# A change to a kernel

A Trainium2 kernel in raw Bass. Each change is traced through the code before it is run; then its result is given, and at the end why.

## The inputs

From the reference program:

~~~python
D_MODEL = 1024
BATCH = 1
SEQ = 256
DEPTH = 2
CTX_LEN = 256
GRID_W = 64
N_HEADS = 8
HEAD_DIM = 64
ATT_W = N_HEADS * HEAD_DIM
WIN_ROWS = 8
WIN_COLS = 16
HY_W = 512
HY_ORDER = 2
HY_SHORT = 3
HY_EMB = 33
HY_BANDS = (HY_EMB - 1) // 2
HY_FILT = 64
HY_DECAY_TARGET = 1e-2
HY_FAST_PCT = 0.3
HY_SLOW_PCT = 1.5
HY_MAX_DECAY = math.log(HY_DECAY_TARGET) / HY_FAST_PCT
HY_MIN_DECAY = math.log(HY_DECAY_TARGET) / HY_SLOW_PCT
HY_DECAY_SHIFT = 0.05
PROJ_W = 3 * ATT_W + 3 * HY_W + 2 * D_MODEL
D_FF = 2816
N_EXPERTS = 8
TOP_K = 2
N_DENSE = (DEPTH + 1) // 2
N_MOE = DEPTH // 2
N_MOD = 6
EPS = 1e-6
kernel_name = "hybrid_na_hyena_moe_dit_block"
_drawn_inputs = setup_inputs
def setup_inputs(seed: int = 0) -> dict:
    key = jax.random.key(seed)
    ks = jax.random.split(key, 32)
    f32 = jnp.float32
    def nrm(k, shape, s):
        return s * jax.random.normal(k, shape, f32)
    D = D_MODEL
    return {
        'x': nrm(ks[0], (BATCH, SEQ, D), 1.0),
        'c': nrm(ks[1], (BATCH, D), 1.0),
        'ctx': nrm(ks[2], (BATCH, CTX_LEN, D), 1.0),
        'c_ctx': nrm(ks[3], (D,), 1.0),
        'w_mod': nrm(ks[4], (DEPTH, D, N_MOD * D), 0.5 * D ** -0.5),
        'b_mod': nrm(ks[5], (DEPTH, N_MOD * D), 0.02),
        'norm1_g': 1.0 + nrm(ks[6], (DEPTH, D), 0.02),
        'norm2_g': 1.0 + nrm(ks[7], (DEPTH, D), 0.02),
        'w_in': nrm(ks[8], (DEPTH, D, PROJ_W), D ** -0.5),
        'rpb': nrm(ks[9], (DEPTH, N_HEADS, 2 * WIN_ROWS - 1, 2 * WIN_COLS - 1), 0.1),
        'hy_conv_w': nrm(ks[10], (DEPTH, HY_SHORT, 3 * HY_W), HY_SHORT ** -0.5),
        'hy_conv_b': nrm(ks[11], (DEPTH, 3 * HY_W), 0.02),
        'hy_w1': nrm(ks[12], (DEPTH, HY_EMB, HY_FILT), HY_EMB ** -0.5),
        'hy_b1': nrm(ks[13], (DEPTH, HY_FILT), 0.1),
        'hy_w2': nrm(ks[14], (DEPTH, HY_FILT, HY_FILT), HY_FILT ** -0.5),
        'hy_b2': nrm(ks[15], (DEPTH, HY_FILT), 0.1),
        'hy_w3': nrm(ks[16], (DEPTH, HY_FILT, HY_ORDER * HY_W), 0.05 * HY_FILT ** -0.5),
        'hy_freq': 1.0 + nrm(ks[17], (DEPTH, 2, HY_FILT), 0.02),
        'hy_bias': nrm(ks[18], (DEPTH, HY_ORDER, HY_W), 0.5),
        'w_pa': nrm(ks[19], (DEPTH, ATT_W, D), ATT_W ** -0.5),
        'w_pb': nrm(ks[20], (DEPTH, HY_W, D), HY_W ** -0.5),
        'w_o': nrm(ks[21], (DEPTH, D, D), D ** -0.5),
        'ffn_w1': nrm(ks[22], (N_DENSE, D, D_FF), D ** -0.5),
        'ffn_w3': nrm(ks[23], (N_DENSE, D, D_FF), D ** -0.5),
        'ffn_w2': nrm(ks[24], (N_DENSE, D_FF, D), D_FF ** -0.5),
        'moe_router': nrm(ks[25], (N_MOE, D, N_EXPERTS), D ** -0.5),
        'moe_w1': nrm(ks[26], (N_MOE, N_EXPERTS, D, D_FF), D ** -0.5),
        'moe_w3': nrm(ks[27], (N_MOE, N_EXPERTS, D, D_FF), D ** -0.5),
        'moe_w2': nrm(ks[28], (N_MOE, N_EXPERTS, D_FF, D), D_FF ** -0.5),
        'final_g': 1.0 + nrm(ks[29], (D,), 0.02),
    }
def setup_inputs(seed=0):
    import zlib
    import numpy as np
    out = dict(_drawn_inputs(seed))
    spreads = {}
    factors = {'norm1_g': 6.966,
     'norm2_g': 15.917,
     'rpb': 48.185,
     'hy_conv_b': 8.0,
     'hy_b1': 3.435,
     'hy_b2': 2.899,
     'hy_freq': 8.0,
     'final_g': 8.87}
    for name, (base, spread) in spreads.items():
        noise = np.random.default_rng([zlib.crc32(name.encode()), seed]).standard_normal(out[name].shape)
        drawn = base * np.exp(spread * noise) if base else spread * noise
        out[name] = __import__('jax').numpy.asarray(drawn.astype(out[name].dtype))
    for name, factor in factors.items():
        out[name] = (out[name] * factor).astype(out[name].dtype)
    return out
~~~

## The kernel

This version passes the check below. Parts that the changes do not touch are left out, as marked.

~~~python
import math
from contextlib import ExitStack
import numpy as np
import concourse.bass as bass
from concourse import mybir
F32 = mybir.dt.float32
R32 = mybir.dt.float32r
U32 = mybir.dt.uint32
ALU = mybir.AluOpType
ACT = mybir.ActivationFunctionType
AX = mybir.AxisListType.X
P = 128
D = 1024
DK = D // P
L = 256
TOK = 2 * L
PROJ = 5120
ATT_W, HY_W = 512, 512
OFF_U, OFF_GA, OFF_GB = 1536, 3072, 4096
HEADS, HD = 8, 64
GRID, WIN = 64, 16
RPB_R, RPB_C = 15, 31
FF = 2816
FK = FF // P
NE = 8
BLK = 256
NB = FF // BLK
NFFT = 384
BINS = 96
# ... lines 30 to 41 left out
MOD_U, U_U, QKV_U, MERGE_U, WO_U, UP_U, DOWN_U = 24, 6, 6, 12, 4, 22, 16
MRING = 4
MCH = 48
MTRIPS = MOD_U // MRING
MODB, MTB = 4, 5
SHIFT1, SCALE1, GATE1, SHIFT2, SCALE2, GATE2 = range(6)
# ... lines 48 to 54 left out
    base, n = [{}, {}], 0
# ... lines 56 to 59 left out
        for name, count in stages:
# ... lines 61 to 63 left out
def build(nc, t, out):
    base, n_units = unit_bases()
    top = ExitStack()
    with top:
        def sem(name):
            return top.enter_context(nc.semaphore(name))
        def sb(stack, name, shape, dt=F32):
            return stack.enter_context(nc.sbuf_tensor(name, shape, dt))
        X = sb(top, "x_residual", [P, DK, TOK])
        small = sb(top, "small_inputs", [P, N_SMALL])
        def part_of(name, spec=None, **sizes):
# ... lines 75 to 78 left out
        ident = part_of("ident")
        flip = part_of("flip")
        bmod = part_of("b_mod")
        g1 = part_of("norm1_g", "p (l k) -> p l k", l=2)
# ... lines 83 to 91 left out
        mod = sb(top, "modulation", [P, 2 * MCH, 2])
        na1 = sb(top, "norm1_scale", [P, DK, 2])
        na2 = sb(top, "norm2_scale", [P, DK, 2])
        rs = sb(top, "rms", [P, TOK])
        mrow = rs[:, 0:BLK]
        sq = sb(top, "squares", [P, 2, TOK])
        act1 = sb(top, "filter_act", [P, L])
        PS = top.enter_context(nc.psum_tensor("psum", [P, 8, 512], F32))
        st = ExitStack()
        raw = sb(st, "raw_units", [P, 2, 2048])
        WH = sb(st, "units_hi", [P, 2, 2048], R32)
        WL = sb(st, "units_lo", [P, 2, 2048], R32)
        m1 = ExitStack()
        mring = sb(m1, "mod_units", [P, MRING, 2048])
        m1.close()
        HH = sb(st, "h_hi", [P, DK, TOK], R32)
        HL = sb(st, "h_lo", [P, DK, TOK], R32)
        def place(name, kb, shape, dt=F32):
            with ExitStack() as here:
                if kb:
                    sb(here, "gap_" + name, [P, int(kb * 256)])
                return sb(here, name, shape, dt)
        spec = place("filter_spectra", 0, [BINS, 2, 5, HY_W])
        dftf = place("dft_forward", 20, [P, 2, 4 * BINS])
        dfti = place("dft_inverse", 23, [BINS, 4, L])
        UV = place("hyena_v", 27, [P, 4, TOK])
        UX = [place("hyena_x1", 35, [P, 4, TOK]), place("hyena_x2", 43, [P, 4, TOK])]
        mlp = place("filter_mlp", 35, [P, N_MLP])
        arg = place("sine_argument", 37, [P, 2, L])
        turns = place("sine_turns", 39, [P, L])
        part = place("sine_part", 40, [P, L])
        act0 = place("filter_act0", 41, [P, L])
# ... lines 124 to 130 stand in the diff
        VT = place("tokens_major", 51, [P, 2, HY_W])
        Y = place("product_spectrum", 59, [BINS, 4, HY_W])
        pt = place("product_terms", 75, [BINS, 2, HY_W])
# ... lines 134 to 138 left out
        bias = place("att_bias", 59, [P, HEADS, 6 * GRID])
        mask = place("att_mask", 71, [P, 6 * GRID])
        S = place("scores", 73, [P, 2, TOK])
# ... lines 142 to 152 left out
        MDH = place("mid_hi", 0, [P, FK, TOK], R32)
        MDL = place("mid_lo", 44, [P, FK, TOK], R32)
# ... lines 155 to 166 left out
        mo_h = sb(mt, "moe_h", [P, DK, L])
# ... lines 168 to 190 left out
        tri = sb(mo, "before", [P, P])
# ... lines 192 to 194 left out
        x_in = sem("x_in")
        mlp_in, tap_in, dft_in = sem("mlp_in"), sem("tap_in"), sem("dft_in")
# ... lines 197 to 200 left out
        unit_done = sem("unit_done")
        evac = sem("evac")
        dve_chain = sem("dve_chain")
# ... lines 204 to 209 stand in the diff
        setup_done = sem("setup_done")
        f_pe, f_po, f_ac, f_dv = (sem("f_" + s) for s in ("pe", "po", "ac", "dv"))
        n_sq, n_pe, n_rt = sem("n_sq"), sem("n_pe"), sem("n_rt")
        n_t, n_hi, n_lo = sem("n_t"), sem("n_hi"), sem("n_lo")
# ... lines 214 to 217 left out
        a_on, a_ot, a_hi, a_lo = (sem("a_" + s) for s in ("on", "ot", "hi", "lo"))
        a_flip, a_bias = sem("a_flip"), sem("a_bias")
        m_sig, m_sum, m_hi, m_lo = (sem("m_" + s) for s in ("sig", "sum", "hi", "lo"))
        up_silu, up_mid, up_hi, up_lo = (sem("up_" + s) for s in ("silu", "mid", "hi", "lo"))
# ... lines 222 to 233 left out
        def mslot(l, i, n):
            if l or i == 0:
                return mring[:, n, :]
            if n < MRING - 1:
                return mslots[n][:]
            return mslot1[:] if i == 1 else mslot2[:]
        evb, n = [{}, {}], 0
# ... lines 241 to 246 left out
        norm_c0 = [0, 0, 0, L, L]
        items_before = [0, 16, 32, 48, 56]
        block = top.enter_context(nc.Block())
        @block.sync
        def _(sp):
            def load(u, s, dst, src):
                sp.dma_start(dst, src).then_inc(raw_in[s], 16)
            def free(u):
                if not isinstance(u, int) or u >= 2:
                    sp.wait_ge(lo_done, u - 1)
            def unit(w, u):
# ... lines 258 to 281 stand in the diff
                    with sp.Fori(0, U_U // 2) as i:
                        for s in range(2):
                            free(b["u"] + 2 * i + s)
                            load(0, s, raw[:, s, :], unit(t["w_in"][l], 2 * i + (OFF_U // BLK + s)))
# ... lines 286 to 299 left out
                if l == 0:
                    with sp.Fori(0, NB) as i:
                        for s, w in enumerate(("ffn_w1", "ffn_w3")):
                            free(b["up"] + 2 * i + s)
                            load(0, s, raw[:, s, :], unit(t[w], i))
                    def down_loads(i):
# ... lines 306 to 321 stand in the diff
                with sp.Fori(0, NE) as e:
                    E0 = g * NE + e
                    for j, (kind, b) in enumerate(ORDER):
                        sp.wait_ge(e_lo, NU + NU * E0 + slot_before(j, RAW) + 1)
                        src = unit((t["moe_w1"], t["moe_w3"], t["moe_w2"])[kind], e * NB + b)
                        sp.dma_start(eraw[:, j % RAW, :], src).then_inc(e_in[j % RAW], 16)
            experts(0)
            sp.wait_ge(flag_ready, 1)
            with sp.If(sp.value_load(overi[0:1, 0:1], min_val=0, max_val=1) == 1):
                experts(1)
            sp.wait_ge(o_ready, DK)
            sp.dma_start(out.rearrange("(k p) t -> p k t", p=P), X[:, :, L:TOK]).then_inc(out_done, 16)
            sp.wait_ge(out_done, 16)
        @block.gpsimd
        def _(pool):
            def load(dst, src, s):
                pool.dma_start(dst, src).then_inc(s, 16)
# ... lines 339 to 352 stand in the diff
            def sine_argument(j):
                pool.wait_ge(f_ac, 2 * j + 1)
                a = arg[:, j, :]
                link(TS(a, a, mlp[:, FB_AT + 2 * j + 1:FB_AT + 2 * j + 2], None, ALU.mult))
# ... lines 357 to 363 left out
                sine_argument(j)
            for l in range(2):
                if l == 1:
# ... lines 367 to 374 stand in the diff
                rp = t["rpb"]
                for h in range(HEADS):
                    for half in range(2):
                        first = ((l * HEADS + h) * RPB_R + 5 - half) * RPB_C + WIN - GRID
                        src = bass.AP(rp.tensor, first, [[1, GRID], [RPB_C, 6], [1, GRID]])
                        load(bias[half * GRID:(half + 1) * GRID, h, :].rearrange("p (r c) -> p r c", r=6), src, bias_in)
            pool.wait_ge(unit_done, n_units)
# ... lines 382 to 384 left out
        def _(act):
            A = nc.scalar.activation
            def hi(u, s, half):
                act.wait_ge(raw_in[s], 16 * half + 16)
                if not isinstance(u, int) or u >= 2:
                    act.wait_ge(unit_done, u - 1)
                A(WH[:, s, :], raw[:, s, :], ACT.Copy).then_inc(hi_done, 1)
            def ahead(b, n, s):
                u = b + n + 2
                half = (u - s) // 2 if isinstance(u, int) else None
                hi(u, s, half)
# ... lines 396 to 439 stand in the diff
            att_n = att_q = 0
            for l in range(2):
# ... lines 442 to 454 stand in the diff
                    act.wait_ge(unit_done, b["u"] + n + 1)
                    for j in range(2):
                        m = 2 * n + j
                        A((UV, *UX)[m // 4][:, m % 4, c0:TOK], PS[:, 2 * (n % 2) + j, c0:TOK], ACT.Identity,
                          bias=cb[:, l, m:m + 1], scale=cw[:, l, 1, m:m + 1]).then_inc(c_ac, 1)
# ... lines 460 to 495 left out
                mb = 4 * l
                if l == 0:
                    act.nop().then_inc(m_sig, 1)
                with act.Fori(0, 2) as i:
                    for n in range(6):
                        pair, kind = n // 3, n % 3
                        ahead_loop(b["merge"], i, 6, n)
                        act.wait_ge(unit_done, b["merge"] + 6 * i + n + 1)
                        if kind < 2:
                            act.wait_ge(m_lo, mb + 2 * i + pair + 1)
                            dst = sga if kind == 0 else sgb
                            A(dst[:, :, c0:TOK], PS[:, 2 * kind:2 * kind + 2, c0:TOK], ACT.Sigmoid).then_inc(m_sig, 1)
# ... lines 508 to 517 stand in the diff
                    with act.Fori(0, NB) as i:
                        ahead_loop(b["up"], i, 2, 0)
                        act.wait_ge(unit_done, b["up"] + 2 * i + 1)
                        act.wait_ge(up_lo, i + 1)
                        A(sq[:, :, :], PS[:, 0:2, :], ACT.Silu).then_inc(up_silu, 1)
# ... lines 523 to 531 stand in the diff
                    norm_hi(3, SHIFT2, RH)
            for c in range(2):
                act.wait_ge(r_mask, c + 1)
                A(gt[:, c, 1:2], gt[:, c, 0:1], ACT.Exp).then_inc(r_ev, 1)
            for c in range(2):
                for hf in range(2):
                    act.wait_ge(h_tr, 2 * c + hf + 1)
                    A(mo_ht[:, c, hf * 512:(hf + 1) * 512], PS[:, 2 * c + hf, :], ACT.Copy).then_inc(h_ev, 1)
# ... lines 540 to 584 left out
                expert(NE - 1, True)
                act.wait_ge(sc_ev, 4 + 4 * NE * (g + 1))
            experts(0)
# ... lines 588 to 594 stand in the diff
            TT, TS, STT = V_.tensor_tensor, V_.tensor_scalar, V_.scalar_tensor_tensor
            chain = Chain(dve, dve_chain)
            link = chain.link
            def lo(u, s):
                dve.wait_ge(hi_done, u + 1)
                TT(WL[:, s, :], raw[:, s, :], WH[:, s, :].bitcast(F32), ALU.subtract).then_inc(lo_done, 1)
            def mod_row(l, i):
                dve.wait_ge(md_pe, MOD_U * l + MRING * i + MRING)
                V_.tensor_copy(mrow, PS[:, MODB, 0:BLK]).then_inc(md_row, 1)
            def mod_out(l, i):
                dve.wait_ge(md_tr, MTRIPS * l + i + 1)
                m = bass.ds(MCH * l + 2 * MRING * i, 2 * MRING)
                turned = PS[:, MTB, 0:BLK].rearrange("p (j n x) -> p n j x", j=2, n=MRING)[:, :, :, 0:2]
                TT(mod[:, m, :].rearrange("p (n j) s -> p n j s", j=2), turned,
                   bmod[:, m].rearrange("p (n j) -> p n j", j=2).unsqueeze(3).to_broadcast([P, MRING, 2, 2]),
                   ALU.add).then_inc(md_out, 1)
# ... lines 611 to 622 stand in the diff
                    k, s = todo[j]
                    it = first + j
                    dve.wait_ge(n_hi, it + 1 if q < 3 else first + 2 * (j + 1))
                    dst = slice(0, L) if q == 3 else slice(s * L, (s + 1) * L)
                    STT(hl[:, k, dst], sq[:, it % 2, 0:L], mod[:, mb + k, s:s + 1],
                        hh[:, k, dst].bitcast(F32), ALU.add, ALU.subtract).then_inc(n_lo, 1)
                for j, (k, s) in enumerate(todo):
                    it = first + j
                    if j >= 2:
                        dve.wait_ge(n_lo, it - 1)
                    STT(sq[:, it % 2, 0:L], X[:, k, s * L:(s + 1) * L], scale[:, k, s:s + 1],
# ... lines 634 to 641 stand in the diff
            V_.memset(eps[:], EPS).then_inc(setup_done, 1)
            dve.sem_inc(evac, 2)
            dve.wait_ge(setup_done, 3)
            conv_items = conv_c = 0
            att_n = att_q = 0
            for l in range(2):
                b = base[l]
                c0 = 0 if l == 0 else L
                ns = 2 - l
                def decayed(l):
                    dve.wait_ge(f_pe, 11 * l + 3)
# ... lines 653 to 659 stand in the diff
                        link(STT(scale[:, :, s], mod[:, MCH * l + which * DK:MCH * l + (which + 1) * DK, s], 1.0,
# ... lines 661 to 674 stand in the diff
                    for j in range(2):
                        m = 2 * n + j
# ... lines 677 to 680 left out
                        link(STT(row[:, sl, 1:L], pv[:, sl, 0:L - 1], cw[:, l, 0, m:m + 1],
                                 row[:, sl, 1:L], ALU.mult, ALU.add))
                        last = STT(row[:, sl, 0:L - 1], pv[:, sl, 1:L], cw[:, l, 2, m:m + 1],
# ... lines 684 to 690 stand in the diff
                dve.wait_ge(evac, evb[l]["qkv"])
                for o in range(2):
                    for s in range(l, 2):
# ... lines 694 to 711 left out
                        cols = slice(s * L, (s + 1) * L)
# ... lines 713 to 771 left out
                with dve.Fori(0, 2) as i:
                    chain.enter(i, 2, 2)
                    for n in range(6):
                        pair, kind = n // 3, n % 3
                        lo(b["merge"] + 6 * i + n + 2, n % 2)
                        if kind == 2:
                            q = 4 * l + 2 * i + pair
                            dve.wait_ge(unit_done, b["merge"] + 6 * i + n + 1)
# ... lines 780 to 782 left out
                            TT(sga[:, :, c0:TOK], sga[:, :, c0:TOK], sgb[:, :, c0:TOK], ALU.add).then_inc(m_sum, 1)
                            dve.wait_ge(m_hi, q + 1)
                            mm = bass.ds(2 * (2 * i + pair), 2)
# ... lines 786 to 793 stand in the diff
                            m = 2 * n + j
                            cols = slice(s * L, (s + 1) * L)
# ... lines 796 to 801 stand in the diff
                        dve.nop().then_inc(credit, 1)
                    with dve.Fori(0, NB) as i:
                        lo(b["up"] + 2 * i + 2, 0)
                        lo(b["up"] + 2 * i + 3, 1)
                        dve.wait_ge(up_silu, i + 2)
                        dve.wait_ge(unit_done, b["up"] + 2 * i + 2)
                        TT(sq[:, :, :], sq[:, :, :], PS[:, 2:4, :], ALU.mult).then_inc(up_mid, 1)
# ... lines 809 to 832 stand in the diff
                    TT(RTL[:], router, RTH[:].bitcast(F32), ALU.subtract).then_inc(r_split, 1)
                    norm_lo(3, SHIFT2, na2, RH, RL)
            for c in range(2):
# ... lines 836 to 840 left out
                TT(gt[:, c, 0:1], tv[:, c, 1:2], tv[:, c, 0:1], ALU.subtract).then_inc(r_mask, 1)
# ... lines 842 to 932 left out
        def _(pe):
            MM, TR = nc.tensor.matmul, nc.tensor.transpose
            def mm3(o, wh, wl, xh, xl, first, last):
                MM(o, wh, xh, start=first, stop=False)
                MM(o, wh, xl, start=False, stop=False)
                return MM(o, wl, xh, start=False, stop=last)
            def ready(u):
                pe.wait_ge(lo_done, u + 1)
            def cols(s, k, j):
                a = k * BLK + j * P
                return slice(a, a + P)
            def features(s, banks, c0, xh, xl, ks=range(DK), wk=None):
                for j in range(2):
                    for n, k in enumerate(ks):
                        w = n if wk is None else wk + n
# ... lines 948 to 956 stand in the diff
                if l or i:
                    pe.wait_ge(md_row, MTRIPS * l + i)
                rows = P // MRING
# ... lines 960 to 966 stand in the diff
                            pe.wait_ge(m_in[n], 16)
                        last = MM(PS[n * rows:(n + 1) * rows, MODB, 0:BLK], svec[:, k, :],
                                  mslot(l, i, n)[:, k * BLK:(k + 1) * BLK], start=k == 0, stop=k == DK - 1)
                        if k == DK - 1:
                            last.then_inc(md_pe, 1)
            def mod_turn(l, i):
                pe.wait_ge(md_row, MTRIPS * l + i + 1)
                if l or i:
                    pe.wait_ge(md_out, MTRIPS * l + i)
# ... lines 976 to 1008 stand in the diff
            pos = mlp[0:33, POS_AT:POS_AT + L]
            for l in range(2):
                last = MM(PS[64 * l:64 * l + 64, 6, 0:L], mlp[0:33, FW1_AT + 64 * l:FW1_AT + 64 * l + 64], pos, start=True, stop=True)
# ... lines 1012 to 1042 stand in the diff
                for o in range(2):
                    for s in range(l, 2):
                        n = conv_items
# ... lines 1046 to 1130 left out
                with pe.Fori(0, 2) as i:
                    for n in range(6):
# ... lines 1133 to 1143 left out
                        last.then_inc(unit_done, 1)
                pe.wait_ge(m_lo, 4 * l + 5)
                for n in range(WO_U):
# ... lines 1147 to 1181 stand in the diff
                x_ = slice(c * P, (c + 1) * P)
                for k in range(DK):
                    MM(PS[:, c, 0:NE], RH[:, k, x_], RTH[:, k, :], start=k == 0, stop=False)
# ... lines 1185 to 1288 left out
        self.eng, self.sem, self.n, self.i, self.per = eng, sem, 0, None, 0
    def enter(self, i, per, trips):
        self.i, self.per, self.trips, self.start = i, per, trips, self.n
# ... lines 1292 to 1305 left out
    decay = np.exp(-dist[:, None] * rates[None, :]) + 0.05
# ... lines 1307 to 1379 left out
~~~

## The check

Each version is built for the chip and then run in the instruction-level simulator with its race detector on. The run must end, and the outputs must be finite and agree with the reference within bounds. A version can fail by a data race, a semaphore race, a deadlock, NaN or inf, wrong values, a read of memory that it has not written, or a refusal by the build. The simulator fills memory that was never written with NaN and refuses most reads of bytes that still belong to an earlier tile. The race detector takes semaphore waits and drains, with what follows from them, as order. Queue order serves between TensorE's matmuls and transposes, except in the row-tile case below; on another engine it does not order a compute instruction's write after an earlier compute instruction's read, whatever the distance. It also counts as data races, when nothing orders them, two engines on one PSUM bank and 32-partition quadrant, reads included; two matmuls from different row tiles of one tiling mode into one bank and quadrant; and two Pool instructions in which different Q7 cores both read or both write the same 16 partitions, the cores being counted from each operand's start partition. A wait on an engine's compute instruction covers its earlier compute instructions. Most reads of SBUF or PSUM bytes last written under another tensor's name are refused, padding included.

## Change 1, to the kernel above

~~~diff
--- before.py
+++ after.py
@@ -124,7 +124,9 @@
         decays = [place("decay0", 59, [P, 2, 2, HY_W]), place("decay1", 88, [P, 2, 2, HY_W])]
         dftks = [place("dft_filter0", 79, [P, 2, 5 * BINS]), place("dft_filter1", 96, [P, 2, 5 * BINS])]
         taps = place("filter_taps", 67, [P, 2, 2, HY_W])
+        tapss = [taps[:], decays[1][:].rearrange("p c o w -> p o c w")]
         fw3 = place("filter_w3", 75, [P, 2, HY_W])
+        fw3s = [fw3[:], mring[:, 0, 0:2 * HY_W].rearrange("p (o c) -> p o c", o=2)]
         mslots = [place("mod0_units_a", 83, [P, 2048]), place("mod0_units_b", 91, [P, 2048]),
                   place("mod0_units_c", 51, [P, 2048])]
         mslot1, mslot2 = place("mod0_units_d", 27, [P, 2048]), place("mod0_units_e", 59, [P, 2048])
@@ -204,6 +206,7 @@
         pool_chain = sem("pool_chain")
         s_ready = sem("s_ready")
         m_in = [sem(f"m_in{n_}") for n_ in range(MRING)]
+        m1_in = [sem(f"m1_in{n_}") for n_ in range(MRING)]
         m0_in = [sem(f"m0_in{n_}") for n_ in range(MRING)]
         md_pe = sem("md_pe")
         md_row, md_tr, md_out = sem("md_row"), sem("md_turn"), sem("md_out")
@@ -258,24 +261,23 @@
                 if isinstance(u, int):
                     return w[u]
                 return w[bass.ds(u, 1)].rearrange("o p c -> (o p) c")
-            def mod_load(l, i, n):
-                into = m_in if l or i == 0 else m0_in
-                sp.dma_start(mslot(l, i, n), unit(t["w_mod"][l], MRING * i + n)).then_inc(into[n], 16)
+            def mod_load(i, n):
+                into = m0_in if i else m_in
+                sp.dma_start(mslot(0, i, n), unit(t["w_mod"][0], MRING * i + n)).then_inc(into[n], 16)
             for l in range(2):
                 b = base[l]
                 if l == 0:
-                    for n in range(MRING):
-                        mod_load(0, 0, n)
+                    for i in range(2):
+                        for n in range(MRING):
+                            mod_load(i, n)
                     for s in range(2):
                         load(0, s, raw[:, s, :], unit(t["w_in"][l], OFF_U // BLK + s))
-                    for n in range(MRING):
-                        mod_load(0, 1, n)
                     for u in range(2, U_U):
                         for n in range(MRING):
                             sp.wait_ge(md_pe, MRING * (u - 1) + n + 1)
                             if u == 2 and n == MRING - 1:
                                 sp.wait_ge(f_dv, 4)
-                            mod_load(0, u, n)
+                            mod_load(u, n)
                         free(u)
                         load(0, u % 2, raw[:, u % 2, :], unit(t["w_in"][l], OFF_U // BLK + u))
                 else:
@@ -306,16 +308,8 @@
                         for s in range(2):
                             free(b["down"] + 2 * i + s)
                             load(0, s, raw[:, s, 0:11 * P], unit(t["ffn_w2"], 2 * i + s))
-                    def next_mod_loads(i):
-                        for n in range(MRING):
-                            sp.wait_ge(md_pe, MOD_U + MRING * i + n - MRING + 1)
-                            mod_load(1, i, n)
-                    down_loads(0)
-                    sp.wait_ge(unit_done, b["down"])
-                    with sp.Fori(0, MTRIPS) as i:
-                        down_loads(i + 1)
-                        next_mod_loads(i)
-                    down_loads(DK - 1)
+                    with sp.Fori(0, DK) as i:
+                        down_loads(i)
             sp.wait_ge(lo_done, n_units)
             sp.wait_ge(unit_done, n_units)
             def experts(g):
@@ -339,14 +333,12 @@
             load(mlp[:], t["mlp"], mlp_in)
             load(small[:], t["small"], consts_in)
             load(X[:], t["x_all"], x_in)
-            def tap_loads(l):
-                load(fw3[:], t["hy_w3"], tap_in)
-                if l == 0:
-                    load(decays[0][:], t["decay"], tap_in)
-                    load(dftks[0][:], t["dftk"], tap_in)
+            load(fw3s[0], t["hy_w3"], tap_in)
+            load(decays[0][:], t["decay"], tap_in)
+            load(dftks[0][:], t["dftk"], tap_in)
+            def dft_loads():
                 load(dftf[:], t["dftf"], dft_in)
                 load(dfti[:], t["dfti"], dft_in)
-            tap_loads(0)
             chain = Chain(pool, pool_chain)
             link = chain.link
             TS = nc.gpsimd.tensor_scalar
@@ -367,8 +359,16 @@
                     pool.wait_ge(evac, evb[0]["wo"] + 1)
                     load(decays[1][:], t["decay"], tap_in)
                     load(dftks[1][:], t["dftk"], tap_in)
-                    pool.wait_ge(unit_done, base[1]["u"])
-                    tap_loads(1)
+                    pool.wait_ge(unit_done, base[0]["down"])
+                    with pool.Fori(0, MTRIPS) as i:
+                        for n in range(MRING):
+                            pool.wait_ge(md_pe, MOD_U + MRING * i + n - MRING + 1)
+                            src = t["w_mod"][1][bass.ds(MRING * i + n, 1)].rearrange("o p c -> (o p) c")
+                            load(mring[:, n, :], src, m1_in[n])
+                    pool.wait_ge(md_pe, 2 * MOD_U)
+                    load(fw3s[1], t["hy_w3"], tap_in)
+                pool.wait_ge(unit_done, base[l]["u"] + 1 - l)
+                dft_loads()
                 pool.wait_ge(y_z, (4 if l == 0 else 6))
                 pool.wait_ge(y_lo, (2 if l == 0 else 3))
                 load(mask[:], t["mask"], bias_in)
@@ -396,44 +396,41 @@
             def ahead_loop(b, i, stride, n):
                 u0 = b + n + 2
                 hi(u0 + stride * i, n % 2, u0 // 2 + (stride // 2) * i)
-            def norm_roots(q):
+            def norm_square(q, k):
                 c0 = norm_c0[q]
-                if q == 0:
-                    act.wait_ge(x_in, 16)
-                elif q < 4:
-                    act.wait_ge(evac, (None, evb[0]["wo"] + WO_U, evb[0]["down"] + DK, evb[1]["wo"] + WO_U)[q])
-                for k in range(DK):
-                    if 8 * q + k >= 2:
-                        act.wait_ge(n_pe, 8 * q + k - 1)
-                    if q and k < 2:
-                        act.wait_ge(n_lo, items_before[q])
-                    A(sq[:, k % 2, c0:TOK], X[:, k, c0:TOK], ACT.Square).then_inc(n_sq, 1)
+                kreg = not isinstance(k, int)
+                if kreg or 8 * q + k >= 2:
+                    act.wait_ge(n_pe, 8 * q + k - 1)
+                slot = k % 2
+                A(sq[:, slot, c0:TOK], X[:, k, c0:TOK], ACT.Square).then_inc(n_sq, 1)
+            def norm_root(q):
+                c0 = norm_c0[q]
                 act.wait_ge(n_pe, 8 * q + 8)
                 A(rs[:, c0:TOK], PS[:, 7, c0:TOK], ACT.Sqrt, bias=eps[:, 0:1], scale=1.0 / D).then_inc(n_rt, 1)
-            def norm_hi(q, shift, hh):
+            def norm_hi(q, shift, hh, first=0, count=2 * DK):
                 mb = MCH * (q // 2) + shift * DK
                 streams = range(1 if q == 3 else 0, 2)
-                it = items_before[q]
-                for k in range(DK):
-                    for s in streams:
-                        act.wait_ge(n_t, it + 1)
-                        dst = hh[:, k, 0:L] if q == 3 else hh[:, k, s * L:(s + 1) * L]
-                        A(dst, sq[:, it % 2, 0:L], ACT.Identity,
+                todo = [(k, s) for k in range(DK) for s in streams]
+                for j in range(first, min(first + count, len(todo))):
+                    k, s = todo[j]
+                    it = items_before[q] + j
+                    act.wait_ge(n_t, it + 1)
+                    dst = hh[:, k, 0:L] if q == 3 else hh[:, k, s * L:(s + 1) * L]
+                    A(dst, sq[:, it % 2, 0:L], ACT.Identity,
+                      bias=mod[:, mb + k, s:s + 1]).then_inc(n_hi, 1)
+                    if q == 3:
+                        A(mo_h[:, k, :], sq[:, it % 2, 0:L], ACT.Identity,
                           bias=mod[:, mb + k, s:s + 1]).then_inc(n_hi, 1)
-                        if q == 3:
-                            A(mo_h[:, k, :], sq[:, it % 2, 0:L], ACT.Identity,
-                              bias=mod[:, mb + k, s:s + 1]).then_inc(n_hi, 1)
-                        it += 1
             act.wait_ge(consts_in, 16)
             act.wait_ge(setup_done, 3)
             A(svec[:, :, 0:2], cvec, ACT.Silu).then_inc(s_ready, 1)
-            def spectra_out(l):
-                for q in range(10):
-                    act.wait_ge(f_pe, 11 * l + 4 + q)
-                    A(spec[:, q // 5, q % 5, :], PS[0:BINS, q % 8, :], ACT.Copy).then_inc(f_ac, 1)
-            def filter_act(j):
+            def spectrum_out(l, q):
+                act.wait_ge(f_pe, 11 * l + 4 + q)
+                A(spec[:, q // 5, q % 5, :], PS[0:BINS, (q + 2 * l) % 8, :], ACT.Copy).then_inc(f_ac, 1)
+            def filter_arg(j):
                 act.wait_ge(f_pe, j + 1)
                 A(arg[:, j, :], PS[:, 6, 0:L], ACT.Identity, bias=mlp[:, FB_AT + 2 * j:FB_AT + 2 * j + 1]).then_inc(f_ac, 1)
+            def filter_sine(j):
                 act.wait_ge(f_po, j + 1)
                 A((act0, act1)[j][:], arg[:, j, :], ACT.Sin).then_inc(f_ac, 1)
             conv_items = 0
@@ -442,13 +439,28 @@
                 b = base[l]
                 c0 = 0 if l == 0 else L
                 if l == 0:
-                    filter_act(0)
-                    filter_act(1)
+                    filter_arg(0)
+                    filter_sine(0)
+                    filter_arg(1)
+                    act.wait_ge(x_in, 16)
+                    for k in range(DK):
+                        norm_square(0, k)
+                    norm_root(0)
+                    filter_sine(1)
                     for s in range(2):
                         hi(s, s, 0)
-                norm_roots(2 * l)
-                spectra_out(l)
-                norm_hi(2 * l, SHIFT1, HH)
+                    early = 0
+                else:
+                    for q in range(2):
+                        spectrum_out(l, q)
+                    norm_root(2)
+                    for q in range(2, 5):
+                        spectrum_out(l, q)
+                    early = 5
+                for q in range(early, 10):
+                    spectrum_out(l, q)
+                    norm_hi(2 * l, SHIFT1, HH, 2 * (q - early), 2)
+                norm_hi(2 * l, SHIFT1, HH, 2 * (10 - early))
                 for n in range(U_U):
                     u = b["u"] + n + 2
                     hi(u, n % 2, u // 2)
@@ -508,10 +520,14 @@
                         else:
                             act.wait_ge(m_sum, mb + 2 * i + pair + 2)
                             A(MH[:, bass.ds(2 * (2 * i + pair), 2), c0:TOK], sga[:, :, c0:TOK], ACT.Copy).then_inc(m_hi, 1)
+                act.wait_ge(n_lo, items_before[2 * l + 1])
                 for n in range(WO_U):
                     if l == 0 or n < 2:
                         hi(b["wo"] + n + 2, n % 2, b["wo"] // 2 + (n + 2) // 2)
-                norm_roots(2 * l + 1)
+                    act.wait_ge(evac, evb[l]["wo"] + n + 1)
+                    for k in range(2 * n, 2 * n + 2):
+                        norm_square(2 * l + 1, k)
+                norm_root(2 * l + 1)
                 if l == 0:
                     norm_hi(1, SHIFT2, HH)
                     act.nop().then_inc(up_silu, 1)
@@ -523,9 +539,13 @@
                         ahead_loop(b["up"], i, 2, 1)
                         act.wait_ge(up_mid, i + 2)
                         A(MDH[:, bass.ds(2 * i, 2), :], sq[:, :, :], ACT.Copy).then_inc(up_hi, 1)
-                    with act.Fori(0, DK) as i:
+                    act.wait_ge(up_lo, NB + 1)
+                    for m in range(DK):
                         for n in range(2):
-                            ahead_loop(b["down"], i, 2, n)
+                            u = b["down"] + 2 * m + n + 2
+                            hi(u, n, u // 2)
+                        act.wait_ge(evac, evb[0]["down"] + m + 1)
+                        norm_square(2, m)
                 else:
                     act.wait_ge(unit_done, n_units)
                     A(RTH[:], router, ACT.Copy).then_inc(r_split, 1)
@@ -588,7 +608,9 @@
             act.wait_ge(flag_ready, 1)
             with act.If(act.value_load(overi[0:1, 0:1], min_val=0, max_val=1) == 1):
                 experts(1)
-            norm_roots(4)
+            for k in range(DK):
+                norm_square(4, k)
+            norm_root(4)
         @block.vector
         def _(dve):
             V_ = nc.vector
@@ -611,12 +633,13 @@
             def mod_both(l, i):
                 mod_row(l, i)
                 mod_out(l, i)
-            def norm_lo(q, shift, scale, hh, hl, between=None):
-                mb = MCH * (q // 2) + shift * DK
+            def norm_reciprocal(q):
                 c0 = norm_c0[q]
-                streams = range(1 if q == 3 else 0, 2)
                 dve.wait_ge(n_rt, q + 1)
                 link(V_.reciprocal(rs[:, c0:TOK], rs[:, c0:TOK]))
+            def norm_lo(q, shift, scale, hh, hl):
+                mb = MCH * (q // 2) + shift * DK
+                streams = range(1 if q == 3 else 0, 2)
                 todo = [(k, s) for k in range(DK) for s in streams]
                 first = items_before[q]
                 def low(j):
@@ -634,8 +657,6 @@
                         rs[:, s * L:(s + 1) * L], ALU.mult, ALU.mult).then_inc(n_t, 1)
                     if j:
                         low(j - 1)
-                    if between:
-                        between(j)
                 low(len(todo) - 1)
             V_.memset(ones[:], 1.0).then_inc(setup_done, 1)
             V_.memset(svec[:], 0.0).then_inc(setup_done, 1)
@@ -653,7 +674,7 @@
                     dve.wait_ge(tap_in, 16 * 3 * (l + 1))
                     for o in range(2):
                         for pc in range(2):
-                            TT(taps[:, o, pc, :], PS[:, 2 * o + pc, :], decays[l][:, pc, o, :],
+                            TT(tapss[l][:, o, pc, :], PS[:, 2 * l + 2 * o + pc, :], decays[l][:, pc, o, :],
                                ALU.mult).then_inc(f_dv, 1)
                 def norm_scale(scale, which, g):
                     for s in range(2):
@@ -661,14 +682,18 @@
                                  g[:, l, :], ALU.add, ALU.mult))
                 if l == 0:
                     dve.wait_ge(consts_in, 16)
-                    for i in range(2):
-                        mod_both(0, i)
+                    norm_reciprocal(0)
+                    mod_both(0, 0)
+                    decayed(0)
+                    mod_both(0, 1)
                     for s in range(2):
                         lo(s, s)
                     dve.wait_ge(md_out, 2)
                     dve.wait_ge(x_in, 16)
-                decayed(l)
-                norm_scale(na1, SCALE1, g1)
+                    norm_scale(na1, SCALE1, g1)
+                else:
+                    norm_scale(na1, SCALE1, g1)
+                    norm_reciprocal(2)
                 norm_lo(2 * l, SHIFT1, na1, HH, HL)
                 for n in range(U_U):
                     lo(b["u"] + n + 2, n % 2)
@@ -684,7 +709,9 @@
                                    row[:, sl, 0:L - 1], ALU.mult, ALU.add)
                     last.then_inc(evac, 1)
                     if l == 0 and n < MTRIPS - 2:
-                        mod_both(0, 2 + n)
+                        mod_row(0, 2 + n)
+                    if l == 0 and 1 <= n < MTRIPS - 1:
+                        mod_out(0, 1 + n)
                 if l == 0:
                     dve.wait_ge(md_out, MTRIPS)
                 norm_scale(na2, SCALE2, g2)
@@ -786,8 +813,6 @@
                             TT(ML[:, mm, c0:TOK], sga[:, :, c0:TOK], MH[:, mm, c0:TOK].bitcast(F32), ALU.subtract).then_inc(m_lo, 1)
                     chain.exit()
                 for n in range(WO_U):
-                    if l == 0 or n < 2:
-                        lo(b["wo"] + n + 2, n % 2)
                     dve.wait_ge(unit_done, b["wo"] + n + 1)
                     for j in range(2):
                         for s in range(l, 2):
@@ -796,6 +821,9 @@
                             last = STT(X[:, m, cols], PS[:, 2 * (n % 2) + j, cols], mod[:, MCH * l + GATE1 * DK + m, s:s + 1],
                                        X[:, m, cols], ALU.mult, ALU.add)
                     last.then_inc(evac, 1)
+                    if l == 0 or n < 2:
+                        lo(b["wo"] + n + 2, n % 2)
+                norm_reciprocal(2 * l + 1)
                 if l == 0:
                     norm_lo(1, SHIFT2, na2, HH, HL)
                     for credit in (up_mid, up_lo):
@@ -809,24 +837,21 @@
                         dve.wait_ge(up_hi, i + 1)
                         TT(MDL[:, bass.ds(2 * i, 2), :], sq[:, :, :], MDH[:, bass.ds(2 * i, 2), :].bitcast(F32),
                            ALU.subtract).then_inc(up_lo, 1)
-                    def down_pair(i, mods):
-                        for mm in range(2):
-                            for s in range(2):
-                                lo(b["down"] + 4 * i + 2 * mm + s + 2, s)
-                            if mods:
-                                mod_row(1, 2 * i + mm)
-                            dve.wait_ge(unit_done, b["down"] + 4 * i + 2 * mm + 2)
-                            for s in range(2):
-                                cols = slice(s * L, (s + 1) * L)
-                                xm = X[:, bass.ds(2 * i + mm, 1), cols].rearrange("p m t -> p (m t)")
-                                last = STT(xm, PS[:, mm, cols], mod[:, bass.ds(GATE2 * DK + 2 * i + mm, 1), s],
-                                           xm, ALU.mult, ALU.add)
-                            last.then_inc(evac, 1)
-                            if mods:
-                                mod_out(1, 2 * i + mm)
-                    with dve.Fori(0, MTRIPS // 2) as i:
-                        down_pair(i, True)
-                    down_pair(MTRIPS // 2, False)
+                    for m in range(DK):
+                        lo(b["down"] + 2 * m + 2, 0)
+                        if m < MTRIPS:
+                            mod_row(1, m)
+                        if m == DK - 1:
+                            decayed(1)
+                        dve.wait_ge(unit_done, b["down"] + 2 * m + 2)
+                        for s in range(2):
+                            cols = slice(s * L, (s + 1) * L)
+                            last = STT(X[:, m, cols], PS[:, m % 2, cols], mod[:, GATE2 * DK + m, s:s + 1],
+                                       X[:, m, cols], ALU.mult, ALU.add)
+                        last.then_inc(evac, 1)
+                        lo(b["down"] + 2 * m + 3, 1)
+                        if m < MTRIPS:
+                            mod_out(1, m)
                     dve.wait_ge(md_out, 2 * MTRIPS)
                 else:
                     dve.wait_ge(r_split, 1)
@@ -948,9 +973,9 @@
                         last = mm3(PS[:, banks + j, c0:TOK], WH[:, s, cols(s, w, j)], WL[:, s, cols(s, w, j)],
                                    xh[:, k, c0:TOK], xl[:, k, c0:TOK], n == 0, n == len(ks) - 1)
                 return last
-            def norm_sums(q):
+            def norm_sums(q, ks=range(DK)):
                 c0 = norm_c0[q]
-                for k in range(DK):
+                for k in ks:
                     pe.wait_ge(n_sq, 8 * q + k + 1)
                     MM(PS[:, 7, c0:TOK], ones[:], sq[:, k % 2, c0:TOK], start=k == 0, stop=k == DK - 1).then_inc(n_pe, 1)
             def mod_units(l, i):
@@ -960,7 +985,7 @@
                 for k in range(DK):
                     for n in range(MRING):
                         if k == 0 and l:
-                            pe.wait_ge(m_in[n], 16 * (i + 2))
+                            pe.wait_ge(m1_in[n], 16 * (i + 1))
                         elif k == 0 and i:
                             pe.wait_ge(m0_in[n], 16 * i)
                         elif k == 0:
@@ -976,33 +1001,51 @@
                 for j in range(2):
                     last = TR(PS[:, MTB, j * P:(j + 1) * P], mrow[:, j * P:(j + 1) * P], ident)
                 last.then_inc(md_tr, 1)
+            def streamed(q, c0):
+                per = (items_before[q + 1] - items_before[q]) // DK
+                for k in range(DK):
+                    pe.wait_ge(n_lo, items_before[q] + per * (k + 1))
+                    for j in range(2):
+                        last = mm3(PS[:, j, c0:TOK], WH[:, 0, cols(0, k, j)], WL[:, 0, cols(0, k, j)],
+                                   HH[:, k, c0:TOK], HL[:, k, c0:TOK], k == 0, k == DK - 1)
+                return last
             def hyena_inputs(l):
                 for n in range(U_U):
                     ready(base[l]["u"] + n)
                     if n >= 2 or l:
                         pe.wait_ge(evac, evb[l]["u"] + n - 1)
-                    features(n % 2, 2 * (n % 2), L * l, HH, HL).then_inc(unit_done, 1)
+                    if n == 0:
+                        streamed(2 * l, L * l).then_inc(unit_done, 1)
+                    else:
+                        features(n % 2, 2 * (n % 2), L * l, HH, HL).then_inc(unit_done, 1)
+                    if l == 0 and 1 <= n < MTRIPS - 1:
+                        mod_turn(0, 1 + n)
                     if l == 0 and n < MTRIPS - 2:
                         mod_units(0, 2 + n)
-                        mod_turn(0, 2 + n)
                 pe.wait_ge(evac, evb[l]["qkv"])
             def filter_taps(l):
                 pe.wait_ge(tap_in, 16 * 3 * (l + 1))
                 r = slice(64 * l, 64 * l + 64)
                 for o in range(2):
                     for pc in range(2):
-                        last = MM(PS[:, 2 * o + pc, :], act1[r, pc * P:(pc + 1) * P], fw3[r, o, :],
+                        last = MM(PS[:, 2 * l + 2 * o + pc, :], act1[r, pc * P:(pc + 1) * P], fw3s[l][r, o, :],
                                   start=True, stop=True)
                 last.then_inc(f_pe, 1)
             def filter_spectra(l):
                 pe.wait_ge(f_dv, 4 * l + 4)
-                pe.wait_ge(n_rt, 2 * l + 1)
                 for q in range(10):
+                    bank = (q + 2 * l) % 8
+                    if l and q == 2:
+                        norm_sums(2, [DK - 1])
+                    if bank == 7:
+                        pe.wait_ge(n_rt, 2 * l + 1)
+                    if l and q == 6:
+                        pe.wait_ge(evac, evb[0]["down"] + DK)
                     if q >= 8:
                         pe.wait_ge(f_ac, 10 * l + 5 + q - 8)
                     o, g = q // 5, q % 5
                     for c in range(2):
-                        last = MM(PS[0:BINS, q % 8, :], dftks[l][:, c, g * BINS:(g + 1) * BINS], taps[:, o, c, :],
+                        last = MM(PS[0:BINS, bank, :], dftks[l][:, c, g * BINS:(g + 1) * BINS], tapss[l][:, o, c, :],
                                   start=c == 0, stop=c == 1)
                     last.then_inc(f_pe, 1)
             pe.wait_ge(mlp_in, 16)
@@ -1012,31 +1055,25 @@
             last.then_inc(f_pe, 1)
             pe.wait_ge(setup_done, 3)
             pe.wait_ge(s_ready, 1)
-            mod_units(0, 0)
             pe.wait_ge(f_ac, 2)
             for l in range(2):
                 r = slice(64 * l, 64 * l + 64)
                 last = MM(PS[r, 6, 0:L], mlp[r, FW2_AT:FW2_AT + 64], act0[r, :], start=True, stop=True)
             last.then_inc(f_pe, 1)
+            norm_sums(0)
+            mod_units(0, 0)
             mod_turn(0, 0)
+            pe.wait_ge(f_ac, 4)
+            filter_taps(0)
             mod_units(0, 1)
             mod_turn(0, 1)
-            pe.wait_ge(f_ac, 4)
             conv_items = 0
             att_n = att_q = 0
             for l in range(2):
                 b = base[l]
                 c0 = 0 if l == 0 else L
-                if l == 1:
-                    pe.wait_ge(md_out, 2 * MTRIPS)
-                    pe.wait_ge(evac, evb[0]["down"] + DK)
-                    norm_sums(2)
-                filter_taps(l)
-                if l == 0:
-                    norm_sums(0)
-                    pe.wait_ge(md_out, 2)
+                pe.wait_ge(md_out, MTRIPS * 2 if l else 2)
                 filter_spectra(l)
-                pe.wait_ge(n_lo, items_before[2 * l] + 16)
                 pe.wait_ge(f_ac, 10 * l + 14)
                 hyena_inputs(l)
                 pe.wait_ge(dft_in, 16 * 2 * (l + 1))
@@ -1147,35 +1184,42 @@
                     ready(b["wo"] + n)
                     pe.wait_ge(evac, evb[l]["wo"] + n - 1)
                     features(n % 2, 2 * (n % 2), c0, MH, ML).then_inc(unit_done, 1)
-                norm_sums(2 * l + 1)
+                    if n:
+                        norm_sums(2 * l + 1, (2 * n - 2, 2 * n - 1))
+                norm_sums(2 * l + 1, (DK - 2, DK - 1))
                 if l == 0:
-                    pe.wait_ge(n_lo, items_before[1] + 16)
-                    with pe.Fori(0, NB) as i:
+                    ready(b["up"])
+                    pe.wait_ge(evac, evb[0]["wo"] + WO_U)
+                    streamed(1, 0).then_inc(unit_done, 1)
+                    def up_second(i):
+                        ready(b["up"] + 2 * i + 1)
+                        pe.wait_ge(up_mid, i + 1)
+                        features(1, 2, 0, HH, HL).then_inc(unit_done, 1)
+                    up_second(0)
+                    with pe.Fori(1, NB) as i:
                         ready(b["up"] + 2 * i)
                         pe.wait_ge(up_silu, i + 1)
                         features(0, 0, 0, HH, HL).then_inc(unit_done, 1)
-                        ready(b["up"] + 2 * i + 1)
-                        pe.wait_ge(up_mid, i + 1)
-                        features(1, 2, 0, HH, HL).then_inc(unit_done, 1)
+                        up_second(i)
                     pe.wait_ge(up_lo, NB + 1)
-                    def down_pair(i, mods):
-                        for mm in range(2):
-                            pe.wait_ge(evac, evb[l]["down"] + 2 * i + mm - 1)
-                            for s in range(2):
-                                ready(b["down"] + 4 * i + 2 * mm + s)
-                                for n in range(11):
-                                    w = slice(n * P, (n + 1) * P)
-                                    k = 11 * s + n
-                                    last = mm3(PS[:, mm, :], WH[:, s, w], WL[:, s, w], MDH[:, k, :], MDL[:, k, :],
-                                               k == 0, k == FK - 1)
-                                last.then_inc(unit_done, 1)
-                                if s == 0 and mods:
-                                    mod_units(1, 2 * i + mm)
-                            if mods:
-                                mod_turn(1, 2 * i + mm)
-                    with pe.Fori(0, MTRIPS // 2) as i:
-                        down_pair(i, True)
-                    down_pair(MTRIPS // 2, False)
+                    for m in range(DK):
+                        pe.wait_ge(evac, evb[l]["down"] + m - 1)
+                        for s in range(2):
+                            ready(b["down"] + 2 * m + s)
+                            for n in range(11):
+                                w = slice(n * P, (n + 1) * P)
+                                k = 11 * s + n
+                                last = mm3(PS[:, m % 2, :], WH[:, s, w], WL[:, s, w], MDH[:, k, :], MDL[:, k, :],
+                                           k == 0, k == FK - 1)
+                            last.then_inc(unit_done, 1)
+                            if s == 0 and m:
+                                norm_sums(2, [m - 1])
+                            if s == 0 and m < MTRIPS:
+                                mod_units(1, m)
+                        if m < MTRIPS:
+                            mod_turn(1, m)
+                        if m == DK - 2:
+                            filter_taps(1)
             pe.wait_ge(n_lo, 56)
             pe.wait_ge(r_split, 2)
             for c in range(2):
~~~

### Trace

1. Diff in order, no judgement.
   - Layer 1 taps alias `decays[1]`; layer 1 `fw3` aliases `mring[:, 0, 0:1024]`; new `m1_in`.
   - SP loads only layer 0 modulation units, and the down loads become one loop.
   - Pool issues the layer 1 modulation loads, the `fw3s[1]` load and later `dft_loads`.
   - ACT splits the norms and interleaves spectra, squares and `norm_hi`.
   - DVE splits off `norm_reciprocal`, moves `mod_both` and `decayed`, and unrolls the down loop.
   - PE adds `streamed`, shifts layer 1 filter banks by two, and moves `norm_sums` and `filter_taps`.

2. Is `tapss[1]` in place correctly? `decays[1]` is stored `p c o w`, and its view is `p o c w`. The TT writes `tapss[1][:, o, pc, :]` and reads `decays[1][:, pc, o, :]`, the same bytes of the same tensor. It lies at 88 to 96 KiB, beyond `MDL`, which ends at 88. This closes.

3. Who writes `fw3s[1]`? `mring` is 32 KiB and shares its place with HH plus HL (16 KiB each). Pool waits `unit_done >= base[0]["down"]`, after the last up matmul read HH and HL. The slot waits are `24 + 4i + n - 3`: trip 0, n=0 gives 21, already met; trip 1, n=0 gives 25, the first reader of slot 0; trip 5, n=3 gives 44, matching trip 4's last unit. PE waits `m1_in[n] >= 16*(i+1)`: 16, then 32, up to 96. After `md_pe >= 48` the fw3 load lands under the name `mring`, and layer 1 has three `tap_in` loads, total 96. HH is overwritten by `norm_hi(2, ...)` only after spectra that follow `filter_taps(1)` on PE. This closes.

4. Do the DFT loads arrive in time and space? Layer 0 waits `unit_done >= 1` and writes 20 to 27 KiB. Layer 1 waits `unit_done >= base[1]["u"]`, so all `MDH` reads are over. `dft_in` reaches 32, then 64, as PE expects. This closes.

5. Can the start deadlock? ACT makes `f_ac` 1 and 2, and PE issues the second filter matmul, then `norm_sums(0)`. Squares k=2..7 wait `n_pe` 1..6; `norm_root(0)` waits 8. DVE takes `n_rt` 1 and then `mod_row(0, 0)` at `md_pe` 4; PE turns, DVE adds. `filter_sine(1)` gives `f_ac` 4, `filter_taps(0)` gives `f_pe` 3, and `decayed(0)` follows. No cycle appears.

6. Does `mod_both` after the reciprocal damage anything? The unchanged line is `mrow = rs[:, 0:BLK]`. DVE now runs `norm_reciprocal(0)`, which writes `rs[:, 0:512]`, then `mod_both(0, 0)` and `mod_both(0, 1)`, whose `V_.tensor_copy(mrow, PS[:, MODB, 0:BLK])` writes `rs[:, 0:256]`. Then `norm_lo(0, ...)` multiplies by `rs[:, s * L:(s + 1) * L]`; for s=0 those are columns 0 to 255. The previous order ran both `mod_both` calls before the reciprocal. Stream 0 of the first norm is therefore multiplied by modulation rows, finite numbers, and not by the reciprocal rms. The accesses are ordered (`md_row`, `md_tr`, `md_out`), so this is a value fault, not a race. It would be seen only when outputs are compared.

7. Layer 0 inputs. `streamed(0, 0)` uses banks 0 and 1 after `f_ac >= 14`. ACT pairs ten spectra with 2 `norm_hi` items each; 16 items are covered by the first eight. `mod_turn(0, 1 + n)` for n=1..4 gives turns 2 to 5, matching `mod_out(0, 1 + n)`. Row 3 waits `md_pe` 16, issued after turn 2 has read `mrow`. This closes.

8. Down loop, layer 1 modulation. At m=5 PE does `mod_units(1, 5)`, then `mod_turn(1, 5)`, writing bank 5 (`MTB`) and raising `md_tr` to 12. DVE at m=5 does `lo(down+12)`, `mod_row(1, 5)`, the STTs with `evac`, `lo(down+13)`, and last `mod_out(1, 5)`, which reads `PS[:, MTB, 0:BLK]`, bank 5, and raises `md_out` to 12.

9. At m=6, `DK - 2`, PE runs `filter_taps(1)`, writing `PS[:, 2 * l + 2 * o + pc, :]`: banks 2, 3, 4, 5. Bank 4's reader `mod_row(1, 5)` is covered by `mod_turn`'s wait `md_row >= 12`. Is bank 5's reader `mod_out(1, 5)` covered? PE waits since turn 5 are:
   - `evac >= evb + 5` covers down m=4.
   - `ready(down+12)` and `ready(down+13)` reach the `lo(down+13)` of DVE trip 5, which precedes `mod_out(1, 5)`.
   - `norm_sums(2, [5])` waits `n_sq >= 22`; that square waits `evac >= evb + 6`, raised before `lo(down+13)`.
   - `tap_in >= 96` comes from Pool, whose last wait is `md_pe >= 48`, a PE increment.
   - `mod_turn(1, 5)` itself waits only `md_out >= 11`.

   The first wait that includes `md_out` 12 is `pe.wait_ge(md_out, MTRIPS * 2 if l else 2)`, at the start of layer 1, after these matmuls.

10. The pair is a TensorE write and a VectorE read of bank 5 in all quadrants. The Trainium skill's page "PSUM — Partial Sum Buffer" says two engines in one bank and quadrant collide and must be guarded by semaphore. Many matmuls separate them in time, but the detector takes waits as order, not time. The bytes also overlap: columns 0 to 255 are read, 0 to 511 written. The suspicion stands.

11. Remaining layer 1 spectra: banks are `(q + 2) % 8`. q=5 uses bank 7 after `n_rt >= 3`, and q=6, 7 use banks 0 and 1 after `evac >= evb + 8`. q=0..3 use banks 2 to 5 after `f_dv >= 8`. q=8, 9 reuse 2 and 3 with `f_ac >= 15` and 16. ACT emits spectra 0 and 1 before `norm_root(2)`, while PE needs no later one before the last sum. No hang is found. `up_second(0)` before the loop keeps the credits of `up_mid` and `up_lo`.

12. Two faults remain. The overwritten `rs` gives finite wrong numbers, visible only in the final comparison. The bank 5 write of `filter_taps(1)` against the read of `mod_out(1, 5)` has no ordering wait on any schedule, and the detector meets it during the run. The forecast is a data race.

Verdict before the run: it fails with a data race (chance of passing: 3 in 100).

### Result

The version failed with a data race.

~~~text
PsumBankConflict: PSUM bank conflict (core 0): PE WRITE(psum) and the earlier DVE READ(psum) both use PSUM bank 5, partitions 0-31, and nothing orders them: the earlier instruction is DVE instruction #431 and engine PE is only synchronized with DVE instructions through #430.
Prior Instruction I-3886 : DVE TensorTensor wait:S[md_turn]>=12 out=[dt.float32@modulation_set+176:[[192, 128], [1, 16]]] in=[dt.float32@psum_set+2560:[[4096, 128], [32, 4], [128, 2], [1, 2]], dt.float32@small_inputs_set+360:[[584, 128], [1, 8], [0, 2]]] op=AluOpType.add  update:S[md_out]++1
Current Instruction I-8464 :  PE Matmult out=[dt.float32@psum_set+2560:[[4096, 128], [1, 512]]] in=[dt.float32@mod_units_set+524800:[[8192, 64], [1, 512]], dt.float32@filter_act_set+16512:[[256, 64], [1, 128]]] start_tensor_calc=True stop_tensor_calc=True tile_size=(64, 128) tile_position=(64, 0)  update:S[f_pe]++1
~~~

## Trying a fix

Step 9 found it: the Matmult is `filter_taps(1)` writing bank 5, the TensorTensor is `mod_out(1, 5)`, DVE #431, whose `md_out` 12 PE has not awaited. Step 6's overwritten `rs` needs mending too: moving the reciprocal alone leaves the square root unordered with `mod_row`.

~~~diff
--- before.py
+++ after.py
@@ -446,8 +446,9 @@
                     for k in range(DK):
                         norm_square(0, k)
-                    norm_root(0)
                     filter_sine(1)
                     for s in range(2):
                         hi(s, s, 0)
+                    act.wait_ge(md_tr, 2)
+                    norm_root(0)
                     early = 0
                 else:
@@ -683,5 +684,4 @@
                 if l == 0:
                     dve.wait_ge(consts_in, 16)
-                    norm_reciprocal(0)
                     mod_both(0, 0)
                     decayed(0)
@@ -692,4 +692,5 @@
                     dve.wait_ge(x_in, 16)
                     norm_scale(na1, SCALE1, g1)
+                    norm_reciprocal(0)
                 else:
                     norm_scale(na1, SCALE1, g1)
@@ -1220,4 +1221,5 @@
                             mod_turn(1, m)
                         if m == DK - 2:
+                            pe.wait_ge(md_out, 2 * MTRIPS)
                             filter_taps(1)
             pe.wait_ge(n_lo, 56)
~~~

The `md_out` wait of 12 is met in DVE trip 5, before PE's trip 6 ends, so it closes bank 5 without a cycle. At the start, `md_tr` 2 puts the square root after both reads of `mrow`, and the reciprocal follows. Neither turn needs `n_rt`, `filter_sine(1)` precedes the new ACT wait, and bank 7 still waits for `n_rt`. The main risk is another fault that the stopped run hid, perhaps behind left-out lines. Chance of passing: 82 in 100.

The patched version passed the check.

The run confirms that the bank 5 conflict is gone and that the patched order neither hangs nor races; it was not run on a chip. The `md_out` wait cures that fault. The `rs` hunks keep both buffer uses apart, but no run tested them alone. They give up the first norm's early root and reciprocal, which now come after the first two modulation turns; the early squares and sums stay.

## Why change 1 failed

The deciding rule, given by the check and by the skill page on PSUM, is that two engines on one bank and quadrant need a wait that covers the access itself. Before the change `filter_taps(1)` stood after `pe.wait_ge(md_out, 2 * MTRIPS)`.

On trn2 an actual overlap raises `PSUM_COLLISION`, and reads can return wrong data. After the wait on down+13, 36 matmuls precede the write to bank 5, so overlap is unlikely; nothing guarantees its absence.

The trace in hindsight. The forecast of a data race was right. Step 9 decided it. Its last sentence is false in "first wait": at trip 7 PE's `ready` of unit down+14 waits for a `lo` that DVE runs at trip 6, after `mod_out(1, 5)`, so that wait already covers the read. It too comes after `filter_taps(1)`, so the conclusion holds.

Step 10 is false in "columns 0 to 255 are read": the view keeps `[:, :, :, 0:2]`, which is 4 × 2 × 2 = 16 columns, the highest 225. Bank and bytes still overlap.

Step 4's layer 0 "`unit_done >= 1`" assumes that `base[0]["u"]` is 0, set in left-out lines.

Step 6's fault follows from the code, but its effect on values was not run alone. The patched version lacks it, because both writes of `mrow` and both turns that read it now come before the root and the reciprocal. The first result settles that the simulator reached the down loop without objecting there.

To carry over. When a change moves matmuls earlier into PSUM banks that another pipeline still uses, find the last access of each bank by another engine and check that a PE wait covers that access itself, since a wait on the instruction just before it does not. When a statistic is computed earlier, check that no scratch view of the same buffer is written before its last use.
